# A change to a kernel

A Trainium2 kernel in Tile for eight cores. Each change is traced through the code before it is run; then its result is given, and at the end why.

## The inputs

From the reference program:

~~~python
D_MODEL = 2048
BATCH = 1
SEQ = 1024
DEPTH = 1
GRID_W = 64
CTX_LEN = 256
Q_BLOCK = 128
HEAD_DIM = 128
BRANCH_W = 512
N_BRANCHES = 4
MIX_W = N_BRANCHES * BRANCH_W
A_HEADS = 4
A_KV_HEADS = 2
B_HEADS = 4
NA_KH = 8
NA_KW = 16
C_HEADS = 4
C_KV_HEADS = 2
WINDOW = 128
D_HEADS = 4
MLA_KV_RANK = 512
MLA_NOPE = 128
MLA_ROPE = 64
MLA_V = 128
MLA_QK = MLA_NOPE + MLA_ROPE
ROPE_THETA = 10000.0
EPS = 1e-6
IN_SPLITS = (
    A_HEADS * HEAD_DIM, A_KV_HEADS * HEAD_DIM, A_KV_HEADS * HEAD_DIM, BRANCH_W,
    B_HEADS * HEAD_DIM, B_HEADS * HEAD_DIM, B_HEADS * HEAD_DIM, BRANCH_W,
    C_HEADS * HEAD_DIM, C_KV_HEADS * HEAD_DIM, C_KV_HEADS * HEAD_DIM, BRANCH_W,
    D_HEADS * MLA_QK, MLA_KV_RANK, MLA_ROPE, BRANCH_W,
)
IN_COLS = sum(IN_SPLITS)
kernel_name = 'hybrid_parallel_heads_flow_block'
_drawn_inputs = setup_float32
def setup_float32(seed: int = 0) -> dict:
    key = jax.random.key(0)
    ks = jax.random.split(key, 22)
    f32 = jnp.float32
    def normal(k, shape, scale=1.0):
        return scale * jax.random.normal(k, shape, f32)
    def gain(k, shape):
        return 1.0 + 0.05 * jax.random.normal(k, shape, f32)
    D = D_MODEL
    return {
        'x': normal(ks[0], (BATCH, SEQ, D)),
        'c': normal(ks[1], (BATCH, D)),
        'ctx': normal(ks[2], (BATCH, CTX_LEN, D)),
        'c_ctx': normal(ks[3], (D,)),
        'norm_g': gain(ks[4], (DEPTH, D)),
        'w_ada': normal(ks[5], (DEPTH, D, 3 * D), 0.5 * D ** -0.5),
        'b_ada': normal(ks[6], (DEPTH, 3 * D), 0.01),
        'w_in': normal(ks[7], (DEPTH, D, IN_COLS), D ** -0.5),
        'w_out': normal(ks[8], (DEPTH, MIX_W, D), MIX_W ** -0.5),
        'a_q_g': gain(ks[9], (DEPTH, HEAD_DIM)),
        'a_k_g': gain(ks[10], (DEPTH, HEAD_DIM)),
        'b_q_g': gain(ks[11], (DEPTH, HEAD_DIM)),
        'b_k_g': gain(ks[12], (DEPTH, HEAD_DIM)),
        'b_rpb': normal(ks[13], (DEPTH, B_HEADS, 2 * NA_KH - 1, 2 * NA_KW - 1), 0.1),
        'c_q_g': gain(ks[14], (DEPTH, HEAD_DIM)),
        'c_k_g': gain(ks[15], (DEPTH, HEAD_DIM)),
        'c_sink': normal(ks[16], (DEPTH, C_HEADS), 0.5),
        'd_q_g': gain(ks[17], (DEPTH, MLA_QK)),
        'd_k_g': gain(ks[18], (DEPTH, MLA_QK)),
        'd_kv_g': gain(ks[19], (DEPTH, MLA_KV_RANK)),
        'd_w_uk': normal(ks[20], (DEPTH, MLA_KV_RANK, D_HEADS * MLA_NOPE), MLA_KV_RANK ** -0.5),
        'd_w_uv': normal(ks[21], (DEPTH, MLA_KV_RANK, D_HEADS * MLA_V), MLA_KV_RANK ** -0.5),
    }
def setup_float32(seed=0):
    import zlib
    import numpy as np
    out = dict(_drawn_inputs(seed))
    spreads = {}
    factors = {'ctx': 5.967,
     'norm_g': 8.0,
     'b_ada': 8.0,
     'a_q_g': 8.0,
     'a_k_g': 8.0,
     'b_q_g': 8.0,
     'b_k_g': 8.0,
     'b_rpb': 8.0,
     'c_q_g': 8.0,
     'c_k_g': 8.0,
     'c_sink': 8.0,
     'd_q_g': 8.0,
     'd_k_g': 8.0,
     'd_kv_g': 8.0,
     'd_w_uk': 8.0}
    for name, (base, spread) in spreads.items():
        noise = np.random.default_rng([zlib.crc32(name.encode()), seed]).standard_normal(out[name].shape)
        drawn = base * np.exp(spread * noise) if base else spread * noise
        out[name] = __import__('jax').numpy.asarray(drawn.astype(out[name].dtype))
    for name, factor in factors.items():
        out[name] = (out[name] * factor).astype(out[name].dtype)
    return out
def setup_inputs():
    return {k: jnp.asarray(v).astype(jnp.bfloat16) for k, v in setup_float32(0).items()}
~~~

## The kernel

This version passes the check below. Parts that the changes do not touch are left out, as marked.

~~~python
import ml_dtypes
import numpy as np
from concourse import bass, mybir
from concourse.libnrt import PhysicalAddress, get_dma_mask_from_physical, logical_to_physical_core_id
BF = mybir.dt.bfloat16
FP = mybir.dt.float16
F32 = mybir.dt.float32
ACTF = mybir.ActivationFunctionType
ALU = mybir.AluOpType
AX = mybir.AxisListType
ds = bass.ds
EPS = 1e-6
# ... lines 13 to 55 left out
def kernel(tc, ins, outs):
    nc = tc.nc
    out = outs[0]
    V, S, T, G = nc.vector, nc.scalar, nc.tensor, nc.gpsimd
    ET = mybir.EngineType
    pid = nc.partition_id()
    u = pid % 2
    h = pid // 2
    hp = (pid // 2) % 2
    j = pid // 4
    rope_np, mb_np, mc_np = _tables()
    rope_d = nc.inline_tensor(rope_np.reshape(8, 128, 384).astype(np.float16), name="rope_tab")
# ... lines 68 to 77 left out
    w_ada = ins["w_ada"][0]
    w_out = ins["w_out"][0]
    kp = lambda ap: ap.rearrange("(k p) c -> p k c", p=128)
    def stt(eng, out, in0, scalar, in1, op0, op1, **kw):
        return eng.scalar_tensor_tensor(out, in0, scalar, in1, op0, op1, **kw)
    def bc(ap, n):
        return ap.unsqueeze(1).broadcast_to([128, n, ap.shape[-1]])
    P = tc.sbuf_pool(name="main", bufs=1)
    with P as P:
        def sb(shape, dt, name):
            return P.tile(shape, dt, name=name)
        mod = sb([128, 8, 8], F32, "mod")
# ... lines 90 to 99 left out
        rd_ = sb([128, 10, 580], mybir.dt.uint16, "rd")
        rd = rd_[:].bitcast(FP)
# ... lines 102 to 113 left out
        W1 = P.tile([128, 16, 512], BF, name="W1", tag="wb")
# ... lines 115 to 118 left out
        RP = right.__enter__()
        W3 = RP.tile([128, 16, 512], BF, name="W3", tag="wa3")
        hT = RP.tile([128, 16, 640], FP, name="hT")
# ... lines 122 to 125 left out
        W4 = rt([128, 16, 576], BF, "W4", "wa4")
        W2 = rt([128, 16, 320], BF, "W2")
        hS = rt([128, 16, 256], FP, "hS")
        hD = rt([128, 16, 128], FP, "hD")
        uk = rt([128, 4, 256], BF, "uk")
        grow = rt([128, 1666], BF, "grow")
        gq = rt([128, 576], F32, "gq")
        rq = rt([128, 4, 384], FP, "rq")
        rk = rt([128, 2, 256], FP, "rk")
        rr = rt([128, 128], FP, "rr")
# ... lines 136 to 147 left out
        ) as cc, tc.manual_schedule(engines=engines):
            s_mod, s_ac, s_b, s_d, s_g = cc.sems[:5]
            def send_arms(make, after=None, cc=cc):
                for arm in tc.SwitchCoreId([ET.Pool], n=512):
# ... lines 152 to 154 left out
                    for (dst_rank, src, dst, sem) in make(rank):
# ... lines 156 to 159 left out
                        cc.remote_dma(dst, src, remote_sem=sem, pid=pa.pnc, routing_id=pa.rid, dma_engine_mask=mask)
# ... lines 161 to 163 left out
            def bulk(out, in_, after=None):
                d = nc.sync.dma_start(out=out, in_=in_)
                prev = [after] if after is not None else []
                if len(queue) >= 3:
                    prev.append(queue[-3])
                for p in prev:
                    tc.add_manual_dep(d.ins, p.ins.name, mybir.DependencyInfo(mybir.DependencyClass.Sync, mybir.DependencyReason.DATA),
                                      reason="few loads in flight, so that exchanges pass")
                queue.append(d)
            def load_w(dst, off_expr, n, c2):
                bulk(out=dst[:, c2 * 8:(c2 + 1) * 8, :], in_=kp(w_in[c2 * 1024:(c2 + 1) * 1024, ds(off_expr, n)]))
            def load_w4(q, after=None):
                bulk(after=after, out=W4[:, q * 4:(q + 1) * 4, :], in_=kp(w_in[q * 512:(q + 1) * 512, 5888:6464]))
            st_pool = tc.sbuf_pool(name="start", bufs=1)
            with st_pool as SP, tc.psum_pool(name="ps_start", bufs=1) as PS:
                crow = SP.tile([32, 128], BF, name="crow")
                wa = SP.tile([128, 16, 2, 256], BF, name="wa")
# ... lines 181 to 189 left out
                nc.sync.dma_start(out=crow[16:32, :], in_=ins["c_ctx"].rearrange("(a b) -> a b", b=128))
                nc.sync.dma_start(out=identb[:], in_=id_bf[:, :])
                load_w4(0)
                nc.scalar.dma_start(out=identf[:], in_=id_fp[:, :])
                def load_x(t):
                    bulk(out=xb[t][:], in_=ins["x"][0, ds(u * ((7 - 2 * t) * 128) + t * 128, 128), :])
                bada = ins["b_ada"][0].rearrange("(a b) -> a b", b=128)
                nc.scalar.dma_start(out=crow2[0:2, :], in_=ins["norm_g"][0].rearrange("(a b) -> a b", b=128)[ds(pid * 2, 2), :])
                for s3 in range(3):
# ... lines 199 to 212 stand in the diff
                    if name == "c_sink":
                        nc.gpsimd.dma_start(out=row[:, 1152:1153], in_=ins[name][0:1, ds(h, 1)])
                        pos += 2
# ... lines 216 to 224 stand in the diff
                th = SP.tile([128, 32], F32, name="th")
                S.activation(th[:], ct[:, 0:32], ACTF.Tanh, scale=0.5)
                S.activation(warm[:], epst[:], ACTF.Sqrt)
                th2 = SP.tile([128, 32], F32, name="th2")
                stt(V, th2[:], th[:], 1.0, ct[:, 0:32], ALU.add, ALU.mult)
                V.tensor_scalar(scT[:].rearrange("p a b -> p (a b)"), th2[:], 0.5, None, ALU.mult)
                pc2 = PS.tile([128, 1024], BF, name="pc", tag="tr", bufs=3)
                T.transpose(pc2[:, 0:8], crow2[:], identb[0:8, 0:8])
# ... lines 233 to 238 left out
                def stats(t):
                    xn = SP.tile([128, 2048], FP, name="xn", bufs=3)
                    xns[t] = xn
                    S.activation(xn[:], xb[t][:], ACTF.Square, scale=2048.0 ** -0.5, accum_out=ssx[:, t:t + 1])
                    rsqrt(rsx[:, t:t + 1], ssx[:, t:t + 1])
                    V.tensor_scalar(xn[:], xb[t][:], rsx[:, t:t + 1], None, ALU.mult)
                def transp(t):
                    xn = xns[t]
                    for hf in range(2):
                        pt = PS.tile([128, 8, 128], FP, name="pt", tag="tr", bufs=3)
                        for k8 in range(8):
                            k = hf * 8 + k8
                            T.transpose(pt[:, k8, :], xn[:, k * 128:(k + 1) * 128], identf[:])
                        V.tensor_copy(hT[:, hf * 8:(hf + 1) * 8, t * 128:(t + 1) * 128], pt[:])
                pa = [PS.tile([128, 2], F32, name=f"pa{i}") for i in range(4)]
                def ada(c4):
                    for k in range(c4 * 4, c4 * 4 + 4):
                        for i in range(4):
                            sec, kk = i // 2, i % 2
                            T.matmul(pa[i][:], wa[:, k, sec, kk * 128:(kk + 1) * 128], scT[:, :, k],
                                     start=(k == 0), stop=(k == 15))
                def gains(which):
                    for c0, c1 in which:
                        pg = PS.tile([128, 512], F32, name="pg", tag="tr", bufs=3)
                        T.matmul(pg[:, 0:c1 - c0], orow[:], row[:, c0:c1], start=True, stop=True)
                        if c0 == 0:
                            V.tensor_scalar(gq[:, 0:384], pg[:, 0:384], 128.0 ** -0.5, None, ALU.mult)
                            V.tensor_scalar(gq[:, 384:512], pg[:, 384:512], 192.0 ** -0.5, None, ALU.mult)
                        elif c0 == 512:
                            V.tensor_scalar(gq[:, 512:576], pg[:, 0:64], 192.0 ** -0.5, None, ALU.mult)
                            V.tensor_copy(grow[:, 576:960], pg[:, 64:448])
                        elif c0 == 960:
                            V.tensor_copy(grow[:, 960:1152], pg[:, 0:192])
                            V.tensor_copy(snk[:], pg[:, 192:193])
                        else:
                            V.tensor_copy(grow[:, c0:c1], pg[:, 0:c1 - c0])
# ... lines 275 to 297 stand in the diff
                for c2 in range(2):
                    load_w(W2[:, :, 0:192], h * 192 + 5120, 192, c2)
                    load_w(W2[:, :, 192:320], h * 128 + 2560, 128, c2)
                cc.remote_dma_broadcast_einops(mod[:], sm[:], remote_sem=s_mod, repeat="R p f -> S p R f")
                cc.wait_inc(s_mod, 16, acquire=[mod[:]])
                for i in range(2):
                    o = i * 128
                    G.tensor_tensor(t1k[:, :, o:o + 128], rk[:, :, 0:128], bc(gk[:, o:o + 128], 2), ALU.mult)
                    G.tensor_tensor(t2k[:, :, o:o + 64], rk[:, :, 128:192], bc(gk[:, o + 64:o + 128], 2), ALU.mult)
                    G.tensor_tensor(t2k[:, :, o + 64:o + 128], rk[:, :, 192:256], bc(gk[:, o:o + 64], 2), ALU.mult)
# ... lines 308 to 314 stand in the diff
                    G.tensor_tensor(t1q[:, :, o:o + 128], rq[:, :, 0:128], bc(gq[:, o:o + 128], 4), ALU.mult)
                    G.tensor_tensor(t2q[:, :, o:o + 64], rq[:, :, 128:192], bc(gq[:, o + 64:o + 128], 4), ALU.mult)
                    G.tensor_tensor(t2q[:, :, o + 64:o + 128], rq[:, :, 192:256], bc(gq[:, o:o + 64], 4), ALU.mult)
                G.tensor_copy(t1q[:, :, 256:512], bc(gq[:, 256:512], 4))
# ... lines 319 to 345 stand in the diff
            flip = rt([128, 128], BF, "flip")
            tall = rt([128, 1152], BF, "tall")
            tall2 = rt([128, 1152], BF, "tall2")
            nc.sync.dma_start(out=mct[:].rearrange("p a b -> p (a b)"), in_=mc_d[ds(u, 1), :, :].rearrange("a p f -> (a p) f"))
            nc.sync.dma_start(out=mbt[:].rearrange("p a b -> p (a b)"), in_=mb_d[ds(u, 1), :, :].rearrange("a p f -> (a p) f"))
            Wg = RP.tile([128, 16, 512], BF, name="Wg", tag="wa3")
            for c2 in range(2):
                for i, off in enumerate((1024, 4608, 6464, 3072)):
                    load_w(Wg[:, :, i * 128:(i + 1) * 128], h * 128 + off, 128, c2)
# ... lines 355 to 360 left out
            sg = sb([128, 4, 512], BF, "sg")
# ... lines 362 to 366 left out
            for t in range(4):
                nc.sync.dma_start(out=xr[:, t, :], in_=ins["x"][0, ds(u * ((7 - 2 * t) * 128) + t * 128, 128), ds(h * 512, 512)])
            with tc.sbuf_pool(name="work", bufs=2) as WK, tc.psum_pool(name="ps_proj", bufs=1) as PS:
                def acc():
# ... lines 371 to 384 stand in the diff
                    sq = WK.tile([128, 512], F32, name="sq")
                    S.activation(sq[:, 0:n * 128], ps[:, 0:n * 128], ACTF.Square, scale=128.0 ** -0.5)
                    V.tensor_reduce(ss[:, 0:n], sq[:, 0:n * 128].rearrange("p (a b) -> p a b", b=128), AX.X, ALU.add)
                def rstd_of(ss, n):
# ... lines 389 to 395 left out
                def rope_heads(outap, n, t2, nh, hd):
# ... lines 397 to 401 left out
                    V.tensor_tensor(v3[:, :, 0:half], n3[:, :, half:hd], t3[:, :, 0:half], ALU.mult)
                    V.tensor_tensor(v3[:, :, half:hd], n3[:, :, 0:half], t3[:, :, half:hd], ALU.mult)
                    V.tensor_tensor(outap, outap, v[:, 0:nh * hd], ALU.add)
                stages = []
                def lat(i):
                    st = {}
                    def mm():
# ... lines 409 to 416 stand in the diff
                        sq = WK.tile([128, 512], F32, name="sq")
                        ss = small()
                        S.activation(sq[:], ps[:], ACTF.Square, scale=512.0 ** -0.5, accum_out=ss[:, 0:1])
                        r = rstd_of(ss[:, 0:1], 1)
                        n = WK.tile([128, 512], FP, name="n")
                        stt(V, n[:], ps[:], r[:, 0:1], gkv, ALU.mult, ALU.mult)
                        st["n"] = n
                        sq2 = WK.tile([128, 64], F32, name="sq2")
# ... lines 425 to 434 left out
                    def tr():
# ... lines 436 to 439 left out
                        if i == 0:
                            def mk_d(r):
                                res = []
                                for x in range(8):
# ... lines 444 to 446 left out
                                    else:
                                        res.append((d, sd_[:, 0, :], rd_[:, r + 2, :], s_d))
                                return res
                            send_arms(mk_d)
                            cc.wait_inc(s_d, 96, acquire=[rd_[:]])
                    return mm, vec, tr
                def kv(i):
                    st = {}
# ... lines 455 to 461 stand in the diff
                        sumsq(ps, 2, ss)
# ... lines 463 to 469 stand in the diff
                            V.tensor_tensor(kk_[:], n[:, 0:256], t1k[:, i - 1, :], ALU.mult)
                            rope_heads(kk_[:], n[:, 0:256], t2k[:, i - 1, :], 2, 128)
                        S.copy(sac[:, :, i, 128:256].bitcast(BF), ps[:, 256:512].rearrange("p (a b) -> p a b", b=128))
                        st["kk"] = kk_
                    def tr():
                        tp = trp()
                        for b in range(2):
                            T.transpose(tp[:, b * 128:(b + 1) * 128], st["kk"][:, b * 128:(b + 1) * 128], identf[:])
                        V.tensor_copy(sac[:, :, i, 0:128], tp[:, 0:256].rearrange("p (a b) -> p a b", b=128))
                        if i == 2:
                            send_arms(mk_ac)
                            cc.wait_inc(s_ac, 128, acquire=[ra[:], rc[:]])
                    return mm, vec, tr
                def mk_ac(r):
# ... lines 484 to 486 left out
                    for d in order:
# ... lines 488 to 491 left out
                        if d % 2 == us:
                            if hps == 0:
                                res.append((d, sac[:, 1, :, :], rc[:, 0:3, :], s_ac))
                            else:
                                res.append((d, sac[:, 1, 1:3, :], rc[:, 3:5, :], s_ac))
                        elif hps == 0:
                            res.append((d, sac[:, 1, 0, :], rc[:, 5, :], s_ac))
                        else:
                            res.append((d, sac[:, 1, 2, :], rc[:, 6, :], s_ac))
                    return res
                def q1(t):
# ... lines 503 to 509 stand in the diff
                        sumsq(ps, 4, ss)
# ... lines 511 to 519 stand in the diff
                    def tr():
                        tp = trp()
                        for b in range(3):
                            T.transpose(tp[:, b * 128:(b + 1) * 128], st["qq"][:, b * 128:(b + 1) * 128], identf[:])
                        T.transpose(tp[:, 384:512], st["kb"][:], identf[:])
                        V.tensor_copy(qT[:, 0:3, t * 128:(t + 1) * 128], tp[:, 0:384].rearrange("p (a b) -> p a b", b=128))
                        S.copy(sbb[:, t, 0:128], tp[:, 384:512])
                    return mm, vec, tr
                def q2(t):
# ... lines 529 to 535 stand in the diff
                        sq3 = WK.tile([128, 192], F32, name="sq3")
                        S.activation(sq3[:], p2[:, 0:192], ACTF.Square, scale=192.0 ** -0.5, accum_out=ss[:, 0:1])
                        r = rstd_of(ss[:, 0:1], 1)
# ... lines 539 to 545 stand in the diff
                    def tr():
                        tp = trp()
                        T.transpose(tp[:, 0:128], st["qq"][:, 0:128], identf[:])
                        T.transpose(tp[0:64, 128:256], st["qq"][:, 128:192], identf[:])
                        V.tensor_copy(qT[:, 3, t * 128:(t + 1) * 128], tp[:, 0:128])
                        S.copy(qTr[:, t * 128:(t + 1) * 128], tp[0:64, 128:256])
                    return mm, vec, tr
                def bctx():
# ... lines 554 to 567 stand in the diff
                    def tr():
                        tp = trp()
                        T.transpose(tp[:, 0:128], st["kb"][:], identf[:])
                        V.tensor_copy(sbb[:, 4, 0:128], tp[:, 0:128])
                        send_arms(lambda r: [(r ^ 1, sbb[:, 2:5, :], rb[:], s_b)])
                        cc.wait_inc(s_b, 16, acquire=[rb[:]])
                    return mm, vec, tr
                def bias_loads():
                    def mm():
                        V.memset(spad[:], 0.0)
                        nc.gpsimd.dma_start(out=spad[2:17, 48:79], in_=ins["b_rpb"][0, ds(h, 1), :, :].rearrange("a r c -> (a r) c"))
                        nc.gpsimd.dma_start(out=flip[:], in_=flip_d[:, :])
                        nc.gpsimd.dma_start(out=scratch[:, :], in_=spad[:])
                        for qr in range(2):
                            src = bass.AP(tensor=scratch, offset=(1 - qr) * 128, ap=[[1, 64], [128, 18], [1, 64]])
                            nc.gpsimd.dma_start(out=tall[qr * 64:(qr + 1) * 64, :].rearrange("p (a b) -> p a b", b=64), in_=src)
                    return mm, (lambda: None), (lambda: None)
                def gate_ada():
                    st = {}
                    def mm():
                        pg = acc()
                        for i in range(2):
                            for k in range(16):
                                T.matmul(pg[:, i:i + 1], wag[:, k, i * 128:(i + 1) * 128], scT[:, 0, k:k + 1],
                                         start=(k == 0), stop=(k == 15))
                        st["pg"] = pg
                    def vec():
                        V.tensor_tensor(gown[:], st["pg"][:, 0:2], ct[:, 38:40], ALU.add)
                        send_arms(lambda r: [(r, gown[:], gall[:, r % 2, :], s_g), (r ^ 1, gown[:], gall[:, r % 2, :], s_g)])
                        cc.wait_inc(s_g, 32, acquire=[gall[:]])
                    return mm, vec, lambda: None
                def dkv(i):
                    st = {}
                    def mm():
# ... lines 602 to 609 stand in the diff
                        ss = small()
                        sq3 = WK.tile([128, 192], F32, name="sq3")
                        for q in range(2):
                            S.activation(sq3[:, 0:128], ps[:, q * 256:q * 256 + 128], ACTF.Square, scale=192.0 ** -0.5,
                                         accum_out=ss[:, q:q + 1])
                        ss2 = small("ss2")
                        V.tensor_tensor(ss2[:, 0:2].unsqueeze(2), ss[:, 0:2].unsqueeze(2),
                                        rd[:, 2 * i:2 * i + 2, 576:578].bitcast(F32), ALU.add)
# ... lines 618 to 624 stand in the diff
                        S.copy(vd[:, 2 * i:2 * i + 2, :], ps[:].rearrange("p (a b) -> p a b", b=256)[:, :, 128:256])
                    def tr():
                        tp = trp()
                        for q in range(2):
                            T.transpose(tp[:, q * 128:(q + 1) * 128], st["kx"][q][:, 0:128], identf[:])
                            T.transpose(tp[0:64, 256 + q * 128:384 + q * 128], st["kx"][q][:, 128:192], identf[:])
                        V.tensor_copy(kd[:, 2 * i:2 * i + 2, :], tp[:, 0:256].rearrange("p (a b) -> p a b", b=128))
                        S.copy(kdr[:, 2 * i:2 * i + 2, :], tp[0:64, 256:512].rearrange("p (a b) -> p a b", b=128))
                    return mm, vec, tr
                def mask_b():
                    def vec():
                        for c3 in range(3):
                            pt = acc()
                            T.matmul(pt[:, 0:384], flip[:], tall[:, c3 * 384:(c3 + 1) * 384], start=True, stop=True)
                            V.tensor_copy(tall2[:, c3 * 384:(c3 + 1) * 384], pt[:, 0:384])
                        for dl in range(-2, 4):
                            off = (8 + 2 * dl) * 64 - u * (4 * dl * 64) if dl >= 0 else (8 + 2 * dl) * 64 + u * (-4 * dl * 64)
                            V.tensor_copy(t2b[:, dl + 2, :], tall2[:, ds(off, 128)])
                        for i, (jq, kt) in enumerate(B_PAIRS):
                            V.tensor_tensor(mbt[:, i, :], mbt[:, i, :], t2b[:, kt - jq + 2, :], ALU.add)
                    return (lambda: None), vec, (lambda: None)
                def gate_rows():
                    def mm():
                        dg = WK.tile([128, 4, 128], FP, name="dg", bufs=1)
                        for i in range(4):
                            V.tensor_scalar(dg[:, i, :], identf[:], gall[:, i // 2, i % 2:i % 2 + 1], None, ALU.mult)
                        ps = acc()
# ... lines 652 to 671 stand in the diff
        for q in range(4):
            nc.sync.dma_start(out=wo[:, q * 4:(q + 1) * 4, :], in_=kp(w_out[q * 512:(q + 1) * 512, ds(h * 512, 512)]))
        late = tc.sbuf_pool(name="late", bufs=1, side="right", reuse_waits="tile")
        LP = late.__enter__()
        ro = LP.tile([128, 4, 4, 4, 128], BF, name="ro")
        rf = LP.tile([128, 2, 4, 4, 512], BF, name="rf")
        with tc.collective(replica_groups=[list(range(8))], shared_outs=[ro[:], rf[:]], sems=9) as cc2, \
                tc.manual_schedule(engines=engines):
            s_o = cc2.sems[0:5]
            s_f = cc2.sems[5:9]
            with tc.sbuf_pool(name="attn", bufs=2) as AT, tc.psum_pool(name="ps_attn", bufs=1) as PS:
# ... lines 683 to 689 left out
                class Unit:
# ... lines 691 to 713 left out
                    def scores(self):
# ... lines 715 to 719 left out
                        if self.slot in (0, 2):
                            for c0 in range(0, 10, 4):
                                c1 = min(c0 + 4, 10)
# ... lines 723 to 728 left out
                        else:
                            for c0 in range(0, self.nt, 4):
                                c1 = min(c0 + 4, self.nt)
# ... lines 732 to 771 left out
                    def values(self):
                        if self.slot == 0:
                            tiles_of[self.jq] = (bank("pv", "pv"), AT.tile([128, 512], FP, name="o16"), AT.tile([128, 4, 128], BF, name="ot"))
                        pv, o16, _ = tiles_of[self.jq]
# ... lines 776 to 779 left out
                def gate(i):
                    st = {}
                    def part(a, b):
                        def f():
# ... lines 784 to 788 left out
                            if b == 16:
                                th = AT.tile([128, 512], F32, name="thg")
# ... lines 791 to 794 left out
                def ship(jq, s0, s1, sem):
                    def f():
                        _, o16, ot = tiles_of[jq]
                        tp = bank("to", "tp", FP)
                        for s in range(s0, s1):
                            T.transpose(tp[:, s * 128:(s + 1) * 128], o16[:, s * 128:(s + 1) * 128], identf[:])
                        stt(V, ot[:, s0:s1, :], tp[:, s0 * 128:s1 * 128].rearrange("p (a b) -> p a b", b=128), 0.5,
                            sg[:, s0:s1, jq * 128:(jq + 1) * 128], ALU.mult, ALU.mult)
                        def mk(r):
                            hs = r // 2
                            return [(d, ot[:, s0:s1, :], ro[:, jq, hs, s0:s1, :], sem) for d in (r, r ^ 2, r ^ 4, r ^ 6)]
                        send_arms(mk, cc=cc2)
                        cc2.wait_inc(sem, 48, acquire=[ro[:, jq, :, s0:s1, :]])
                    return f
                def project(t):
                    st = {}
                    def part(a, b):
                        def f():
# ... lines 813 to 818 left out
                            if b == 16:
                                tf = AT.tile([128, 512], F32, name="tf")
                                of = AT.tile([128, 512], BF, name="of")
                                V.tensor_tensor(tf[:], po[:], gtb[:], ALU.mult)
                                V.tensor_tensor(of[:], tf[:], xr[:, t, :], ALU.add)
                                send_arms(lambda r: [(0, of[:], rf[:, r % 2, t, r // 2, :], s_f[t])],
                                          after=lambda r: cc2.wait_inc(s_f[t], 96, acquire=[rf[:, :, t, :, :]]) if r == 0 else None, cc=cc2)
                                for us in range(2):
                                    gt = t if us == 0 else 7 - t
                                    nc.sync.dma_start(out=out[0, gt * 128:(gt + 1) * 128, :],
                                                      in_=rf[:, us, t, :, :].rearrange("p a b -> p (a b)"), cond=(pid == 0))
                        return f
# ... lines 831 to 840 stand in the diff
                    part = project(jq)
                    fill[n + 2][0].append(part(0, 6))
# ... lines 843 to 849 stand in the diff
                units[1].softmax()
                for i, un in enumerate(units):
                    un.transposes()
                    un.denominator()
                    if i + 2 < 16:
                        units[i + 2].scores()
                    for f in fill[i][0]:
# ... lines 857 to 868 left out
~~~

## The check

Each version is built for the chip and then run in the instruction-level simulator with its race detector on. The run must end, and the outputs must be finite and agree with the reference within bounds. A version can fail by a data race, a semaphore race, a deadlock, NaN or inf, wrong values, a read of memory that it has not written, or a refusal by the build. The simulator fills memory that was never written with NaN and refuses most reads of bytes that still belong to an earlier tile. Tile gives a tile its slot at its first write; tiles of one tag take their slots in the order in which the code first writes them, while other ready work may be reordered; a deadlock over slots is found when the kernel is built.

## Change 1, to the kernel above

~~~diff
--- before.py
+++ after.py
@@ -199,14 +199,17 @@
                     nc.scalar.dma_start(out=crow2[2 + 2 * s3:4 + 2 * s3, :], in_=bada[ds(pid * 2 + 16 * s3, 2), :])
                 bulk(out=xb[4][:], in_=ins["ctx"][0, ds(u * 128, 128), :])
                 load_x(0)
-                load_x(1)
-                for c4 in range(4):
-                    rows = slice(c4 * 512, (c4 + 1) * 512)
+                for c2 in range(2):
                     for sec in range(2):
-                        bulk(out=wa[:, c4 * 4:(c4 + 1) * 4, sec, :],
-                             in_=kp(w_ada[rows, ds(pid * 256 + sec * 2048, 256)]))
-                load_x(2)
-                load_x(3)
+                        bulk(out=wa[:, c2 * 8:(c2 + 1) * 8, sec, :],
+                             in_=kp(w_ada[c2 * 1024:(c2 + 1) * 1024, ds(pid * 256 + sec * 2048, 256)]))
+                for t in (1, 2, 3):
+                    load_x(t)
+                for q in range(1, 4):
+                    load_w4(q)
+                nc.sync.dma_start(out=rk[:], in_=rope_d[ds(u * 4 + hp * 2, 2), :, 0:256].rearrange("t p f -> p t f"))
+                nc.sync.dma_start(out=rr[:], in_=rope_d[ds(u * 4 + h, 1), :, 256:384].rearrange("t p f -> (t p) f"))
+                nc.sync.dma_start(out=rq[:], in_=rope_d[ds(u * 4, 4), :, :].rearrange("t p f -> p t f"))
                 pos = 0
                 for name, n in (("a_q_g", 128), ("c_q_g", 128), ("b_q_g", 128), ("d_q_g", 192), ("a_k_g", 128),
                                 ("c_k_g", 128), ("b_k_g", 128), ("d_k_g", 192), ("c_sink", 1), ("d_kv_g", 512)):
@@ -216,9 +219,6 @@
                     else:
                         nc.gpsimd.dma_start(out=row[:, pos:pos + n], in_=ins[name][0:1, :])
                         pos += n
-                nc.gpsimd.dma_start(out=rk[:], in_=rope_d[ds(u * 4 + hp * 2, 2), :, 0:256].rearrange("t p f -> p t f"))
-                nc.gpsimd.dma_start(out=rr[:], in_=rope_d[ds(u * 4 + h, 1), :, 256:384].rearrange("t p f -> (t p) f"))
-                nc.gpsimd.dma_start(out=rq[:], in_=rope_d[ds(u * 4, 4), :, :].rearrange("t p f -> p t f"))
                 pc = PS.tile([128, 1024], BF, name="pc", tag="tr", bufs=3)
                 T.transpose(pc[:, 0:32], crow[:], identb[0:32, 0:32])
                 V.tensor_copy(ct[:, 0:32], pc[:, 0:32])
@@ -275,23 +275,19 @@
                 stats(4)
                 transp(4)
                 stats(0)
-                ada(0)
                 transp(0)
-                ada(1)
-                stats(1)
                 gains([(512, 960), (960, 1154)])
-                transp(1)
-                ada(2)
-                ada(3)
+                for c4 in range(4):
+                    ada(c4)
                 smv = sm[:].rearrange("p (kk w) -> p kk w", kk=2)
                 for kk in range(2):
                     V.tensor_scalar(smv[:, kk, 0:2], pa[2 + kk][:], b1[:, kk:kk + 1], ct[:, 32 + kk:33 + kk], ALU.add, ALU.mult)
                     last = V.tensor_scalar(smv[:, kk, 2:4], pa[kk][:], ct[:, 34 + kk:35 + kk], None, ALU.add)
-                for q in range(1, 4):
-                    load_w4(q, last if q == 1 else None)
                 for c2 in range(2):
                     for i, off in enumerate((512, 4096, 768, 4352)):
                         load_w(W3[:, :, i * 128:(i + 1) * 128], j * 128 + off, 128, c2)
+                bulk(out=uk[:, :, 0:128], in_=kp(ins["d_w_uk"][0][:, ds(h * 128, 128)]))
+                bulk(out=uk[:, :, 128:256], in_=kp(ins["d_w_uv"][0][:, ds(h * 128, 128)]))
                 for c2 in range(2):
                     for i, off in enumerate((0, 3584, 1536, 2048)):
                         load_w(W1[:, :, i * 128:(i + 1) * 128], h * 128 + off, 128, c2)
@@ -308,7 +304,7 @@
                 G.tensor_tensor(t1r[:], rr[:, 0:64], gkd[:, 128:192], ALU.mult)
                 G.tensor_tensor(t2r[:, 0:32], rr[:, 64:96], gkd[:, 160:192], ALU.mult)
                 G.tensor_tensor(t2r[:, 32:64], rr[:, 96:128], gkd[:, 128:160], ALU.mult)
-                stats(2)
+                stats(1)
                 gains([(0, 512), (1154, 1666)])
                 for i in range(2):
                     o = i * 128
@@ -319,27 +315,26 @@
                 G.tensor_tensor(t1q[:, :, 512:576], rq[:, :, 256:320], bc(gq[:, 512:576], 4), ALU.mult)
                 G.tensor_tensor(t2q[:, :, 256:288], rq[:, :, 320:352], bc(gq[:, 544:576], 4), ALU.mult)
                 G.tensor_tensor(t2q[:, :, 288:320], rq[:, :, 352:384], bc(gq[:, 512:544], 4), ALU.mult)
+                m = lambda k, w: mod[:, k // 2, (k % 2) * 4 + w:(k % 2) * 4 + w + 1]
+                def modulate(eng, k, c0, c1, a, b):
+                    if eng is S:
+                        S.activation(hT[:, k, c0:c1], hT[:, k, c0:c1], ACTF.Identity, bias=m(k, b), scale=m(k, a))
+                    else:
+                        V.tensor_scalar(hT[:, k, c0:c1], hT[:, k, c0:c1], m(k, a), m(k, b), ALU.mult, ALU.add)
+                transp(1)
+                stats(2)
                 transp(2)
                 stats(3)
+                for k in range(16):
+                    modulate(S if k % 3 == 2 else V, k, 512, 640, 1, 3)
                 transp(3)
-                m = lambda k, w: mod[:, k // 2, (k % 2) * 4 + w:(k % 2) * 4 + w + 1]
                 for k in range(16):
-                    if k % 3 == 2:
-                        S.activation(hT[:, k, 512:640], hT[:, k, 512:640], ACTF.Identity, bias=m(k, 3), scale=m(k, 1))
-                    else:
-                        V.tensor_scalar(hT[:, k, 512:640], hT[:, k, 512:640], m(k, 1), m(k, 3), ALU.mult, ALU.add)
-                for k in range(16):
-                    if k % 3 == 2:
-                        S.activation(hT[:, k, 0:512], hT[:, k, 0:512], ACTF.Identity, bias=m(k, 2), scale=m(k, 0))
-                    else:
-                        V.tensor_scalar(hT[:, k, 0:512], hT[:, k, 0:512], m(k, 0), m(k, 2), ALU.mult, ALU.add)
+                    modulate(S if k % 3 == 2 else V, k, 0, 512, 0, 2)
                     if k % 4 == 3:
                         k0 = k - 3
                         V.tensor_copy(hD[:, k0:k0 + 4, :], hT[:, k0:k0 + 4, ds(h * 128, 128)])
                 for c4 in range(4):
                     G.tensor_copy(hS[:, c4 * 4:(c4 + 1) * 4, :], hT[:, c4 * 4:(c4 + 1) * 4, ds(hp * 256, 256)])
-            bulk(out=uk[:, :, 0:128], in_=kp(ins["d_w_uk"][0][:, ds(h * 128, 128)]))
-            bulk(out=uk[:, :, 128:256], in_=kp(ins["d_w_uv"][0][:, ds(h * 128, 128)]))
             wag = rt([128, 16, 256], BF, "wag", "wa4")
             bulk(out=wag[:], in_=kp(w_ada[:, ds(pid * 256 + 4096, 256)]))
             spad = rt([24, 128], BF, "spad")
@@ -371,14 +366,20 @@
                     return PS.tile([128, 512], F32, name="acc", tag="acc", bufs=6)
                 def trp():
                     return PS.tile([128, 1024], FP, name="trp", tag="trp", bufs=2)
+                clock = [0.0]
+                pending = []
+                def tick(w):
+                    clock[0] += w
+                    while pending and pending[0][0] <= clock[0]:
+                        pending.pop(0)[1]()
+                def mm_(ps, lhs, rhs, w, **kw):
+                    T.matmul(ps, lhs, rhs, **kw)
+                    tick(w)
                 def group(items):
                     for c in range(2):
-                        for ps, lhs, rhs in items:
+                        for ps, lhs, rhs, n in items:
                             for k in range(c * 8, c * 8 + 8):
-                                T.matmul(ps, lhs(k), rhs(k), start=(k == 0), stop=(k == 15))
-                def proj(ps, lhs, rhs):
-                    for k in range(16):
-                        T.matmul(ps, lhs(k), rhs(k), start=(k == 0), stop=(k == 15))
+                                mm_(ps, lhs(k), rhs(k), n / 512, start=(k == 0), stop=(k == 15))
                 def small(name="ss"):
                     return WK.tile([128, 8], F32, name=name, bufs=4)
                 def sumsq(ps, n, ss):
@@ -409,8 +410,8 @@
                         st["ps"], st["pk"] = acc(), acc()
                         lhs = (lambda k: hD[:, k, :]) if i == 0 else (lambda k: hT[:, k, 512:640])
                         for k in range(16):
-                            T.matmul(st["ps"][:], lhs(k), W4[:, k, 0:512], start=(k == 0), stop=(k == 15))
-                            T.matmul(st["pk"][:, 0:64], lhs(k), W4[:, k, 512:576], start=(k == 0), stop=(k == 15))
+                            mm_(st["ps"][:], lhs(k), W4[:, k, 0:512], 1.0, start=(k == 0), stop=(k == 15))
+                            mm_(st["pk"][:, 0:64], lhs(k), W4[:, k, 512:576], 0.125, start=(k == 0), stop=(k == 15))
                         return []
                     def vec():
                         ps, pk = st["ps"], st["pk"]
@@ -455,7 +456,7 @@
                     def mm():
                         st["ps"] = acc()
                         lhs = (lambda k: hT[:, k, 512:640]) if i == 0 else (lambda k: hS[:, k, (i - 1) * 128:i * 128])
-                        return [(st["ps"][:], lhs, lambda k: W3[:, k, :])]
+                        return [(st["ps"][:], lhs, lambda k: W3[:, k, :], 512)]
                     def vec():
                         ps = st["ps"]
                         ss = small()
@@ -463,7 +464,7 @@
                         r = rstd_of(ss[:, 0:2], 2)
                         n = WK.tile([128, 512], FP, name="n")
                         scale_heads(n, ps, r, 2)
-                        kk_ = WK.tile([128, 256], FP, name="kk_")
+                        kk_ = WK.tile([128, 256], FP, name="kk_", bufs=3)
                         if i == 0:
                             V.tensor_tensor(kk_[:], n[:, 0:256], gk[:, 0:256], ALU.mult)
                         else:
@@ -503,7 +504,7 @@
                     st = {}
                     def mm():
                         st["ps"] = acc()
-                        return [(st["ps"][:], lambda k: hT[:, k, t * 128:(t + 1) * 128], lambda k: W1[:, k, :])]
+                        return [(st["ps"][:], lambda k: hT[:, k, t * 128:(t + 1) * 128], lambda k: W1[:, k, :], 512)]
                     def vec():
                         ps = st["ps"]
                         ss = small()
@@ -511,9 +512,9 @@
                         r = rstd_of(ss[:, 0:4], 4)
                         n = WK.tile([128, 384], FP, name="nq")
                         scale_heads(n, ps, r, 3)
-                        kb = WK.tile([128, 128], FP, name="kb")
+                        kb = WK.tile([128, 128], FP, name="kb", bufs=4)
                         stt(V, kb[:], ps[:, 384:512], r[:, 3:4], gk[:, 256:384], ALU.mult, ALU.mult)
-                        qq = WK.tile([128, 384], FP, name="qq")
+                        qq = WK.tile([128, 384], FP, name="qq", bufs=4)
                         V.tensor_tensor(qq[:], n[:], t1q[:, t, 0:384], ALU.mult)
                         rope_heads(qq[:, 0:256], n[:, 0:256], t2q[:, t, 0:256], 2, 128)
                         st["qq"], st["kb"] = qq, kb
@@ -529,7 +530,7 @@
                     st = {}
                     def mm():
                         st["ps"] = acc()
-                        return [(st["ps"][:, 0:320], lambda k: hT[:, k, t * 128:(t + 1) * 128], lambda k: W2[:, k, :])]
+                        return [(st["ps"][:, 0:320], lambda k: hT[:, k, t * 128:(t + 1) * 128], lambda k: W2[:, k, :], 320)]
                     def vec():
                         p2 = st["ps"]
                         ss = small()
@@ -539,7 +540,7 @@
                         n = WK.tile([128, 192], FP, name="nd")
                         S.mul(n[:], p2[:, 0:192], r[:, 0:1])
                         S.copy(sbb[:, t, 128:256].bitcast(BF), p2[:, 192:320])
-                        qq = WK.tile([128, 192], FP, name="qd")
+                        qq = WK.tile([128, 192], FP, name="qd", bufs=4)
                         V.tensor_tensor(qq[:], n[:], t1q[:, t, 384:576], ALU.mult)
                         rope_heads(qq[:, 128:192], n[:, 128:192], t2q[:, t, 256:320], 1, 64)
                         st["qq"] = qq
@@ -554,14 +555,14 @@
                     st = {}
                     def mm():
                         st["pb"] = acc()
-                        proj(st["pb"][:, 0:128], lambda k: hT[:, k, 512:640], lambda k: W1[:, k, 384:512])
-                        proj(st["pb"][:, 128:256], lambda k: hT[:, k, 512:640], lambda k: W2[:, k, 192:320])
+                        group([(st["pb"][:, 0:128], lambda k: hT[:, k, 512:640], lambda k: W1[:, k, 384:512], 128)])
+                        group([(st["pb"][:, 128:256], lambda k: hT[:, k, 512:640], lambda k: W2[:, k, 192:320], 128)])
                     def vec():
                         pb = st["pb"]
                         ss = small()
                         sumsq(pb, 1, ss)
                         r = rstd_of(ss[:, 0:1], 1)
-                        kb = WK.tile([128, 128], FP, name="kb")
+                        kb = WK.tile([128, 128], FP, name="kb", bufs=4)
                         stt(V, kb[:], pb[:, 0:128], r[:, 0:1], gk[:, 256:384], ALU.mult, ALU.mult)
                         S.copy(sbb[:, 4, 128:256].bitcast(BF), pb[:, 128:256])
                         st["kb"] = kb
@@ -602,8 +603,8 @@
                         ps = acc()
                         for q in range(2):
                             for k in range(4):
-                                T.matmul(ps[:, q * 256:(q + 1) * 256], rd[:, 2 * i + q, k * 128:(k + 1) * 128], uk[:, k, :],
-                                         start=(k == 0), stop=(k == 3))
+                                mm_(ps[:, q * 256:(q + 1) * 256], rd[:, 2 * i + q, k * 128:(k + 1) * 128], uk[:, k, :], 0.5,
+                                    start=(k == 0), stop=(k == 3))
                         st["ps"] = ps
                     def vec():
                         ps = st["ps"]
@@ -618,7 +619,7 @@
                         r = rstd_of(ss2[:, 0:2], 2)
                         st["kx"] = []
                         for q in range(2):
-                            kx = WK.tile([128, 192], FP, name="kx", bufs=4)
+                            kx = WK.tile([128, 192], FP, name="kx", bufs=10)
                             stt(V, kx[:, 0:128], ps[:, q * 256:q * 256 + 128], r[:, q:q + 1], gkd[:, 0:128], ALU.mult, ALU.mult)
                             V.tensor_scalar(kx[:, 128:192], rd[:, 2 * i + q, 512:576], r[:, q:q + 1], None, ALU.mult)
                             st["kx"].append(kx)
@@ -652,20 +653,29 @@
                         T.matmul(ps[:], ones[:], dg[:].rearrange("p a b -> p (a b)"), start=True, stop=True)
                         S.copy(gtb[:], ps[:])
                     return mm, (lambda: None), (lambda: None)
-                stages = [[lat(1)], [lat(0)], [kv(0), kv(1), kv(2)], [q1(0), q1(1)], [dkv(0), dkv(1), dkv(2)], [bias_loads()],
-                          [q1(2), q1(3)], [dkv(3), dkv(4)], [gate_ada()], [q2(0), q2(1)], [q2(2), q2(3)], [mask_b()], [gate_rows(), bctx()]]
-                prev = []
+                def gate_early(i):
+                    st = {}
+                    def mm():
+                        st["ps"] = acc()
+                        return [(st["ps"][:], lambda k: Wg[:, k, i * 128:(i + 1) * 128], lambda k: hT[:, k, 0:512], 512)]
+                    def vec():
+                        th = WK.tile([128, 512], F32, name="thg", bufs=1)
+                        S.activation(th[:], st["ps"][:], ACTF.Tanh, scale=0.5)
+                        stt(V, sg[:, i, :], th[:], 1.0, st["ps"][:], ALU.add, ALU.mult)
+                    return mm, vec, None
+                stages = [[lat(1)], [lat(0)], [kv(0), kv(1), kv(2)], [q1(0), q1(1)], [q1(2), q1(3)], [bias_loads()],
+                          [dkv(0), dkv(1), dkv(2)], [gate_ada()], [q2(0), q2(1)], [dkv(3), dkv(4)], [q2(2), q2(3)], [mask_b()],
+                          [gate_rows(), bctx()], [gate_early(0)], [gate_early(1)]]
                 for st in stages:
                     items = []
                     for mm, vec, tr in st:
                         items += mm() or []
                     group(items)
-                    for tr in prev:
-                        tr()
-                    for mm, vec, tr in st:
+                    for x, (mm, vec, tr) in enumerate(st):
                         vec()
-                    prev = [x[2] for x in st]
-                for tr in prev:
+                        if tr:
+                            pending.append((clock[0] + 15 + 6 * x, tr))
+                for _, tr in pending:
                     tr()
         inner.__exit__(None, None, None)
         wo = P.tile([128, 16, 512], BF, name="wo", tag="wb")
@@ -831,10 +841,10 @@
                     return part
                 units = [Unit(slot, jq) for jq in range(4) for slot in range(4)]
                 fill = {i: ([], []) for i in range(17)}
-                for i in range(4):
+                for i in (2, 3):
                     a, b = gate(i)
-                    fill[i][0].append(a)
-                    fill[i][1].append(b)
+                    fill[2 * i - 4][0].append(a)
+                    fill[2 * i - 3][0].append(b)
                 for jq in range(3):
                     n = 4 * (jq + 1)
                     fill[n][1].append(ship(jq, 0, 4, s_o[jq]))
@@ -843,7 +853,7 @@
                     fill[n + 2][1].append(part(6, 10))
                     fill[n + 3][0].append(part(10, 16))
                 last = project(3)
-                fill[15][1].append(ship(3, 0, 3, s_o[3]))
+                fill[15][0].append(ship(3, 0, 3, s_o[3]))
                 units[0].scores()
                 units[0].softmax()
                 units[1].scores()
~~~

### Trace

1. The hunks, in order.
- Start loads: `wa` arrives in four DMAs of 8 k-rows instead of eight of 4. `load_x(1..3)`, `load_w4(1..3)` and `rk`/`rr`/`rq` follow on the sync queue.
- The gpsimd loads of `rk`/`rr`/`rq` go away.
- All `ada` calls run before `stats(1)`. The `after=last` dependence of `load_w4` goes. `uk` loads sit between W3 and W1.
- `stats(2)` becomes `stats(1)`. `modulate` handles columns 512:640 before `transp(3)`, 0:512 after it.
- The `uk` loads after the pool are removed.
- `tick`, `mm_`, `pending` and a four-field `group` are added; `proj` goes.
- lat, kv, q1, q2, bctx and dkv use them. `kk_` gets 3 slots; `kb`, `qq`, `qd` 4; `kx` 10.
- `gate_early(0)` and `(1)` are new, with `thg` of one slot; the stages are reordered.
- In attention only gates 2 and 3 remain, in `fill[0..3][0]`; `ship(3,0,3)` moves to `fill[15][0]`.

2. `wa` coverage. c2=0 covers k 0..7, rows 0..1023; c2=1 covers k 8..15, rows 1024..2047; each for sec 0 and 1. `kp` of [1024,256] is [128,8,256], equal to the destination. All 32 (k, sec) blocks are written before `ada` reads them. Closed.

3. Is the sync queue a legal home for `rk`, `rr` and `rq`? The table is float16 and the tiles are FP, so nothing is cast; the Trainium skill ties casts and accumulation to GpSimd, and these are plain loads. Shapes [128,2,256], [128,128] and [128,4,384] match the sources. `bulk` waits only on an earlier load, `queue[-3]`, so this queue waits on nothing later here. The GpSimd multiplications read the same tiles, and Tile orders them after the loads. Closed.

4. W4 without `after`. It is the first tile of `wa4`; `load_w4(0)` already wrote a quarter earlier, so no older tile is waited on. The dropped dependence was only a delay: W4's readers still wait on its loads. `uk` has its own untagged allocation with `dkv` as reader, so two early writes harm nothing.

5. Start order. xn has three slots: writes 4, 0, 1, 2, 3, each transposed before the next `stats` except that `stats(3)` comes before the modulate loop and `transp(3)`. At most two are live. `pa` takes four banks and tag `tr` three, seven of eight. `ada` opens four groups at once, but each `pa[i]` is its own tile, so one group's start cannot clear another's bits.

6. Does `modulate` touch a column before its transpose? 512:640 was written by `transp(4)` at the beginning. Columns 0:512 are scaled after `transp(3)`, which writes 384:512. Arguments: context `m(k,1)`, `m(k,3)`; x `m(k,0)`, `m(k,2)`, as in the removed code. `mod` is acquired by `cc.wait_inc(s_mod, 16, ...)`, emitted earlier. hD's copy of k0..k0+3 runs after k%4==3, when all four rows are scaled. Closed.

7. The clock by hand. A lat costs 16 × 1.125 = 18. lat(1): 0 to 18, tr due at 33. lat(0): 18 to 36, so tr(1) is emitted inside it; its own is due at 51. kv: 48 ticks, 36 to 84, tr(lat 0) inside at 51; trs due at 99, 105, 111. q1(0,1): to 116, all three kv trs inside; due 131, 137. q1(2,3): to 148, both popped; due 163, 169, and the bias no-op 163. dkv(0..2): 12 ticks to 160, due 175, 181, 187; gate_ada's no-op 175. q2(0,1): 20 ticks to 180, popping 163, 169, 163, 175; due 195, 201. dkv(3,4): to 188, popping the rest of dkv; due 203, 209. q2(2,3): to 208, popping 195, 201, 203; due 223, 229. bctx: 8 ticks to 216, popping 209; due 237. gate_early runs 216 to 232 to 248 and pops 237. The queue is empty at the end, and each tr appears once.

8. Slots under that order. Is any vec asking for a slot whose last reader is emitted later?
- `n`, two slots: lat(1) and lat(0) hold them until 33 and 51; the kv vecs come at 84.
- `kk_`: three live, three slots.
- `qq` and `kb`: q1(0..3) are four; bctx's `kb` comes at 216, after those trs.
- `qd`: four uses, four slots.
- `kx`: 6 + 4 = 10.
- `acc`, six slots: in the printed lines every tile is consumed in its stage's vec or mm, and no stage with its successor's need exceeds what is already released. The left-out lines 436-439 of lat's `tr` are not relied on.
- `trp`, two slots: each evacuation follows in the same tr.
No cycle.

9. Transposes inside an open accumulation. `tick` follows a matmul, so a tr may fall between k and k+1 of another group. Tile pads PSUM tiles to a bank, and `trp` and `acc` are separate tiles. The skill's PSUM page clears bits only in the bank of the starting write, so the group keeps its sum. bctx's two groups share `pb`, but the first runs k 0..15 before the second starts. Closed.

10. Exchanges. `s_d` is sent in lat(0)'s tr at 51, before dkv's matmuls at 148; `s_ac` at 111; `s_g` in gate_ada's vec before `gate_rows` reads `gall`; `s_b` at 237. Every core emits the same sequence and sends before its wait. Counts 96, 128, 32 and 16 are unchanged.

11. gate_early. `Wg` [128,128] stationary and hT [128,512] moving give [128,512], one F32 bank. `Wg` takes W3's slot after the kv matmuls, emitted well before; its loads depend on no later stage. hT is final. The result is (tanh+1)·ps, completed by the 0.5 in `ship`; `sg[:, i, :]` matches `Wg` block i (offsets 1024 and 4608 are the A and C gates). One PSUM input on VectorE. `thg` with one slot: the second Tanh waits for the first `stt`. Closed.

12. Space in `work`. Growth in bytes per partition: 512 + 512 + 1536 + 768 + 2304 + 2048 = 7680. The total rests on left-out allocations, so it stays an open risk.

13. Attention fills. Gate 2: parts in `fill[0][0]` and `fill[1][0]`; gate 3: 2 and 3. They finish before `ship(0, 0, 4)` in `fill[4][1]`, while sg 0 and 1 are ready earlier. Could the accumulator, now held across an iteration, block its bank? The gate's bank line is left out. `project` keeps `part(0,6)` to `part(10,16)` over the same kind of interval, from `fill[n+2][0]` to `fill[n+3][0]`, which makes a cycle unlikely but not excluded.

14. `ship(3,0,3)` in `fill[15][0]` follows `project(2)`'s last part, appended earlier, so their Pool order stays. It reads o16 of slots 0..2, units 12..14. Whether `values()` of unit 14 precedes iteration 15's first fill is in lines 857-868, left out. That `ship` separates slot 3 suggests per-slot values done in each unit's own iteration.

15. No printed line yields a fault. The riskiest new access is `ship(3,0,3)` reading unit 14's o16, with the accumulator span beside it; what closes the order of its Pool work is `fill[15][0].append(...)` after `part(10, 16)`. Remaining doubt: unseen space and the loop body. The forecast is that the version passes.

Verdict before the run: it passes the check (chance of passing: 77 in 100).

### Result

The version passed the check.

## Why change 1 passed

A near version deadlocked:

~~~text
concourse.bass_interp.DeadlockException: Deadlock detected!
Tile trp_10306 (needed by I-10307, InstMatmult from kernel.py::630) is waiting for a slot of tag 'trp' (without tag= or offset=, a tile's tag is its name) of pool 'ps_proj' (bufs=2); all of that tag's slots are held by trp_10273, trp_10290.
Tile kx_9199 (needed by I-9200, InstTensorScalarPtr from kernel.py::82) is waiting for a slot of tag 'kx' (without tag= or offset=, a tile's tag is its name) of pool 'work' (bufs=4); all of that tag's slots are held by kx_9167, kx_9170, kx_9183, kx_9186.
[cut]
~~~

From that version to this one (the hunks that bear on the fault; 5 others are left out):

~~~diff
--- before.py
+++ after.py
@@ -620,5 +620,5 @@
                         st["kx"] = []
                         for q in range(2):
-                            kx = WK.tile([128, 192], FP, name="kx", bufs=4)
+                            kx = WK.tile([128, 192], FP, name="kx", bufs=10)
                             stt(V, kx[:, 0:128], ps[:, q * 256:q * 256 + 128], r[:, q:q + 1], gkd[:, 0:128], ALU.mult, ALU.mult)
                             V.tensor_scalar(kx[:, 128:192], rd[:, 2 * i + q, 512:576], r[:, q:q + 1], None, ALU.mult)
~~~

The place most easily broken is the deferral of each `tr` past later `vec` calls. By the clock, the three `dkv(0..2)` vecs are emitted at 160 and write 3 × 2 = 6 `kx` tiles. The trs of `q1(2)` and `q1(3)` are due at 163 and 169, and that of `dkv(0)` at 175. With four slots, the fifth `stt(V, kx[:, 0:128], ...)` stops VectorE until the transposes of `dkv(0)` release two tiles. TensorE first runs the two q1 trs, which fill both `trp` slots. Their `V.tensor_copy` evacuations stand behind the stopped `kx` write, so the third `trp` never gets a slot.

The message shows this: `trp_10306` waits with two held, and `kx_9199` with four held. The holders `trp_10273` and `trp_10290` are likely those of `q1(2)` and `q1(3)`. `bufs=10` on `kx` removes the wait, because six are live at most.

The earlier kernel also had four `kx` slots for six writes. There `for tr in prev: tr()` emitted the q1 evacuations before the vecs, so `dkv(0)` found a free `trp`.

The rule comes from the message and the code: where `tc.manual_schedule` fixes the writer's engine's order, a slot must not wait on a reader that itself waits, directly or through another slot, for work queued behind the blocked writer on the writer's engine.

On a chip. No chip run of this version is shown, and a pass in the simulator leaves that open.

The trace in hindsight. The forecast was right. Step 8 decided it, with "`kx`: 6 + 4 = 10" resting on the clock of step 7, which recounts correctly; only six are ever live together, since the trs due at 175, 181 and 187 are emitted before the vecs of `dkv(3)` and `dkv(4)` at 188. Step 8's reason for `trp`, "each evacuation follows in the same tr", is not enough alone: it held in the near version as well.

False: step 5's "except that `stats(3)` comes before the modulate loop". `transp(2)` precedes `stats(3)`, so there is no exception, and one `xn` awaits transposition at a time.

Steps 12, 13 and 14 rested on left-out lines, step 14 also on a guess. The pass settles space, the gate bank and the moved `ship` for the checker.

To carry over. When transposes are deferred past later vector work, count for each tag the tiles written before their first releasing reader is emitted. Where slots are fewer, check whether that reader needs a PSUM slot whose evacuation stands behind the blocked write on the same engine.
